# A change to a kernel

A Trainium2 kernel in Tile. Each change is traced through the code before it is run; then its result is given, and at the end why.

## The inputs

From the reference program:

~~~python
D_MODEL = 1024
BATCH = 1
SEQ = 512
DEPTH = 1
DEC_BATCH = 8
DEC_SEQ = 4
PAST_LEN = 2048
PAGE_SIZE = 128
MIX_WIDTH = D_MODEL
HEAD_DIM = 64
N_ATT_HEADS = (MIX_WIDTH // 2) // HEAD_DIM
ATT_WIDTH = N_ATT_HEADS * HEAD_DIM
N_ML_HEADS = 4
ML_WIDTH = MIX_WIDTH - ATT_WIDTH
ML_DK = ML_WIDTH // N_ML_HEADS
ML_DV = ML_DK
DILATED_PATTERNS = ((128, 1), (512, 4), (2048, 16))
MAX_WINDOW = 2048
ROPE_THETA = 10000.0
D_FF = 256 * ((8 * D_MODEL // 3 + 255) // 256)
ML_CHUNK = 128
NORM_EPS = 1e-6
IN_WIDTH = 3 * ATT_WIDTH + 4 * ML_WIDTH + 2 * N_ML_HEADS
kernel_name = "hymba_dilated_swa_mlstm_macaron_step"
_drawn_inputs = setup_inputs
def setup_inputs(seed: int = 0) -> dict:
    key = jax.random.key(seed)
    ks = jax.random.split(key, 24)
    f32 = jnp.float32
    def nrm(k, shape, scale):
        return jax.random.normal(k, shape, f32) * scale
    def gain(k, shape):
        return 1.0 + 0.02 * jax.random.normal(k, shape, f32)
    win_buf = min(MAX_WINDOW, PAST_LEN)
    return {
        'x_prompt': nrm(ks[0], (BATCH, SEQ, D_MODEL), 1.0),
        'x_sample': nrm(ks[1], (DEC_BATCH, DEC_SEQ, D_MODEL), 1.0),
        'cache_k_win': nrm(ks[2], (DEPTH, DEC_BATCH, win_buf, N_ATT_HEADS, HEAD_DIM), 1.0),
        'cache_v_win': nrm(ks[3], (DEPTH, DEC_BATCH, win_buf, N_ATT_HEADS, HEAD_DIM), 1.0),
        'state_C': nrm(ks[4], (DEPTH, DEC_BATCH, N_ML_HEADS, ML_DK, ML_DV), 0.3),
        'state_n': nrm(ks[5], (DEPTH, DEC_BATCH, N_ML_HEADS, ML_DK), 0.3),
        'state_m': jax.random.uniform(ks[6], (DEPTH, DEC_BATCH, N_ML_HEADS), f32, 0.0, 4.0),
        'ffn1_norm': gain(ks[7], (DEPTH, D_MODEL)),
        'ffn1_w_gate': nrm(ks[8], (DEPTH, D_MODEL, D_FF), D_MODEL ** -0.5),
        'ffn1_w_up': nrm(ks[9], (DEPTH, D_MODEL, D_FF), D_MODEL ** -0.5),
        'ffn1_w_down': nrm(ks[10], (DEPTH, D_FF, D_MODEL), D_FF ** -0.5),
        'mix_norm': gain(ks[11], (DEPTH, D_MODEL)),
        'w_in': nrm(ks[12], (DEPTH, D_MODEL, IN_WIDTH), D_MODEL ** -0.5),
        'q_norm': gain(ks[13], (DEPTH, HEAD_DIM)),
        'k_norm': gain(ks[14], (DEPTH, HEAD_DIM)),
        'b_igate': nrm(ks[15], (DEPTH, N_ML_HEADS), 0.1),
        'b_fgate': jnp.linspace(3.0, 6.0, N_ML_HEADS, dtype=f32)[None, :] + nrm(ks[16], (DEPTH, N_ML_HEADS), 0.1),
        'ml_out_norm': gain(ks[17], (DEPTH, N_ML_HEADS, ML_DV)),
        'w_out': nrm(ks[18], (DEPTH, MIX_WIDTH, D_MODEL), MIX_WIDTH ** -0.5),
        'ffn2_norm': gain(ks[19], (DEPTH, D_MODEL)),
        'ffn2_w_gate': nrm(ks[20], (DEPTH, D_MODEL, D_FF), D_MODEL ** -0.5),
        'ffn2_w_up': nrm(ks[21], (DEPTH, D_MODEL, D_FF), D_MODEL ** -0.5),
        'ffn2_w_down': nrm(ks[22], (DEPTH, D_FF, D_MODEL), D_FF ** -0.5),
    }
def setup_inputs(seed=0):
    import zlib
    import numpy as np
    out = dict(_drawn_inputs(seed))
    spreads = {}
    factors = {'ffn1_norm': 3.079,
     'q_norm': 26.935,
     'k_norm': 8.515,
     'b_igate': 8.0,
     'ml_out_norm': 25.181,
     'ffn2_norm': 7.66}
    for name, (base, spread) in spreads.items():
        noise = np.random.default_rng([zlib.crc32(name.encode()), seed]).standard_normal(out[name].shape)
        drawn = base * np.exp(spread * noise) if base else spread * noise
        out[name] = __import__('jax').numpy.asarray(drawn.astype(out[name].dtype))
    for name, factor in factors.items():
        out[name] = (out[name] * factor).astype(out[name].dtype)
    return out
~~~

## The kernel

This version passes the check below. Parts that the changes do not touch are left out, as marked.

~~~python
from collections import deque
from contextlib import ExitStack
import concourse.bass as bass
import concourse.tile as tile
from concourse import mybir
from concourse._compat import with_exitstack
F32 = mybir.dt.float32
F32R = mybir.dt.float32r
AF = mybir.ActivationFunctionType
OP = mybir.AluOpType
AX = mybir.AxisListType
PSUM = bass.MemoryType.PSUM
DRAM = bass.MemoryType.DRAM
P = 128
D = 1024
S = 512
B = 8
T = 4
NS = B * T
N = S + NS
HN = N // 2
KD = D // P
FF = 2816
NF = FF // P
PARTS = (0, 8, 16, NF)
PLAIN = 4
PAST = 2048
NH = 8
HD = 64
ROW = NH * HD
NM = 4
EPS = 1e-6
NEG = -1.0e30
CH = S // P
FAR = 6
NK = P + T
G = B * NH
V1 = P + 1
HB = B // 2
KS = float(P) ** -0.5
NT2 = 62
SCORE_AHEAD = 1.5
SCORE_PRIO = 1
SWITCH = 0.093
SLACK = 0.4
TABLES = {AF.Silu: 0, AF.Exp: 1, AF.Ln: 1}
class Order:
    def __init__(self):
        self.t = 0.0
        self.clock = {"act": 0.0, "dve": 0.0, "pool": 0.0, "dma": 0.0, "hw": 0.0}
        self.busy, self.warm, self.form = deque(), False, None
        self.ready, self.used = {}, {}
        self.table, self.slack = None, 0.0
        self.threads = []
        self.free = {"mm": [0.0] * 2, "aux": [0.0] * 4}
        self.port = deque(maxlen=8)
    def spawn(self, gen, prio=5, at=0.0, aux=0, cond=None):
        self.threads.append([prio, len(self.threads), at, aux, cond, gen])
        self.threads.sort(key=lambda h: h[0])
    def avail(self, kind, n):
        return n <= len(self.free[kind])
    def take(self, kind, n):
        self.free[kind].sort()
        for _ in range(n):
            self.t = max(self.t, self.free[kind].pop(0))
    def done(self, *tiles, kind="aux"):
        for p in tiles:
            self.free[kind].append(self.used[p.tensor.name][0] + 0.2)
    def runnable(self, h):
        if h[2] > self.t or (h[4] is not None and not h[4]()):
            return False
        return not h[3] or sum(f <= self.t for f in self.free["aux"]) >= h[3]
    def resume(self, h):
        self.take("aux", h[3])
        try:
            y = next(h[5])
        except StopIteration:
            self.threads.remove(h)
            return
        y = y if isinstance(y, tuple) else (y, 0)
        h[2], h[3], h[4] = y[0] + (self.slack if y[1] else 0.0), y[1], (y[2] if len(y) > 2 else None)
    def poll(self):
        again = True
        while again:
            again = False
            for h in list(self.threads):
                if h in self.threads and self.runnable(h):
                    self.resume(h)
                    again = True
                    break
    def idle(self):
        later = [h[2] for h in self.threads if h[2] > self.t] + [f for f in self.free["aux"] if f > self.t]
        assert later, "nothing left to wait for"
        self.t = min(later)
        self.poll()
    def need(self, cond):
        while not cond():
            self.poll()
            if not cond():
                self.idle()
    def finish(self):
        self.poll()
        while self.threads:
            self.idle()
    def tensor_engine(self, at, cost, form):
        if form != self.form:
            self.form, cost = form, cost + SWITCH
        while self.busy and self.busy[0][1] < at - 3.4:
            self.busy.popleft()
        load = sum(b - max(a, at - 3.4) for a, b in self.busy)
        if load < 1.0:
            self.warm = False
        elif load > 3.0:
            self.warm = True
        end = at + cost * (1 if self.warm else 2)
        if self.busy and at - self.busy[-1][1] < 0.02:
            self.busy[-1][1] = end
        else:
            self.busy.append([at, end])
        return end, end
    def R(self, *aps):
        return max(self.ready.get(a.tensor.name, (0.0, ""))[0] for a in aps) + 0.2
    def U(self, *aps):
        return max(self.used.get(a.tensor.name, (0.0, ""))[0] for a in aps) + 0.2
    def after(self, seen, aps, eng):
        t = 0.0
        for a in aps:
            end, by = seen.get(a.tensor.name, (0.0, eng))
            if by == eng == "dma" and seen is self.used:
                continue
            t = max(t, end + (0.0 if by == eng else 0.2))
        return t
    def issue(self, eng, cost, outs, ins, port=False, form=None):
        at = max(self.after(self.ready, ins, eng), self.after(self.used, outs, eng))
        if eng == "pe":
            self.t, end = self.tensor_engine(max(self.t, at), cost, form)
        elif eng == "dma":
            self.clock["hw"] = max(self.clock["hw"], at, self.t) + (0.65 if size(outs[0]) < 1024 else 0.47)
            end = self.clock[eng] = max(self.clock[eng], self.clock["hw"] + 0.65) + cost
            end += 0.77
        else:
            at = max(self.clock[eng], at, self.t)
            if port and eng == "dve":
                for a, b in self.port:
                    at = b if a <= at < b else at
            end = self.clock[eng] = at + cost
            if port and eng == "pool":
                self.port.append((at, end))
        for a in outs:
            self.ready[a.tensor.name] = (end, eng)
        for a in list(ins) + list(outs):
            if end >= self.used.get(a.tensor.name, (0.0, ""))[0]:
                self.used[a.tensor.name] = (end, eng)
def size(ap):
    n = 1
    for x in ap.shape[1:]:
        n *= x
    return n
class Engine:
    def __init__(self, order, name, raw):
        self.order, self.name, self.raw = order, name, raw
    def cost(self, op, out, ins, kw):
        n = max([size(out)] + [size(a) for a in ins])
        sbuf = all(a.space == bass.MemoryType.SB for a in [out] + ins)
        if self.name == "dma":
            b = 4 * size(out) * out.shape[0]
            return max(0.1, b / (3.6e5 if self.order.t > 15.0 else 2.7e5))
        if self.name == "act":
            func = kw.get("func")
            extra = 0.0
            if func in TABLES and TABLES[func] != self.order.table:
                self.order.table = TABLES[func]
                extra = 1.3
            extra += 0.19 if "accum_out" in kw else 0.0
            return extra + (0.18 if op == "copy" else 0.26) + n * 0.75e-3
        if self.name == "pool":
            return 0.1 + n * (2.3e-3 if op == "tensor_tensor" else 1.0e-3 if op == "memset" else 3.4e-3)
        if op == "reciprocal":
            return 0.14 + n * 8.4e-3
        if op == "tensor_tensor_scan":
            return 0.1 + n * 2.3e-3
        if op in ("tensor_scalar", "tensor_copy") and sbuf:
            return 0.15 + n * 0.55e-3
        return 0.15 + n * 1.05e-3
    def __getattr__(self, op):
        fn = getattr(self.raw, op)
        def call(*args, **kw):
            if op == "activation":
                func = args[2]
                if TABLES.get(func) == 1 and self.order.table != 1:
                    self.raw.preload_act_table_set("natural_log_exp_and_others")
            r = fn(*args, **kw)
            if op == "activation":
                kw = dict(kw, func=func)
            aps = [a for a in args if isinstance(a, bass.AP)]
            outs = [kw[k] for k in ("out", "accum_out") if k in kw]
            if "out" not in kw:
                outs.append(aps.pop(0))
            ins = aps + [v for k, v in kw.items() if isinstance(v, bass.AP) and k not in ("out", "accum_out")]
            c = self.cost(op, kw.get("out", args[0] if args else None), ins, kw)
            if op == "dma_start" and self.name == "pool":
                self.order.issue("pool", 1.0, [], ins)
                self.order.issue("dma", 0.1, outs, ins)
            else:
                port = op != "memset" and (len(ins) > 1 or op in ("tensor_scalar", "tensor_copy")) and all(
                    a.space == bass.MemoryType.SB for a in ins)
                self.order.issue(self.name, c, outs, ins, port)
            return r
        return call
@with_exitstack
def hybrid_layer_kernel(ctx: ExitStack, tc: tile.TileContext, I: dict, C: dict, O: list):
    nc = tc.nc
    (y_prompt, y_sample, k_win_p, v_win_p, k_new_s, v_new_s, C_p, n_p, m_p, C_s, n_s, m_s) = O
    I = {k: (v[0] if v.shape[0] == 1 else v) for k, v in I.items()}
    gp = ctx.enter_context(tc.tile_pool(name="glob", bufs=1))
    wp = ctx.enter_context(tc.tile_pool(name="weights", bufs=1))
    pmm = ctx.enter_context(tc.tile_pool(name="pmm", bufs=2, space=PSUM))
    pax = ctx.enter_context(tc.tile_pool(name="pax", bufs=4, space=PSUM))
    dram = ctx.enter_context(tc.tile_pool(name="scratch", bufs=1, space=DRAM))
    ctx.enter_context(tc.manual_schedule())
    od = Order()
    act, dve, pool = Engine(od, "act", nc.scalar), Engine(od, "dve", nc.vector), Engine(od, "pool", nc.gpsimd)
    dma = Engine(od, "dma", nc.sync)
    dma2 = pool
    R, U, done = od.R, od.U, od.done
    def halves(ap):
        return ap.rearrange("p (a b) -> p a b", a=2)
    def aux():
        return pax.tile([P, 512], F32, name="aux", tag="aux")
    def bc(ap, axis, n):
        a = ap.unsqueeze(axis)
        shape = list(a.shape)
        shape[axis] = n
        return a.broadcast_to(shape)
    def t2(name, shape=(P, N), dt=F32):
        return gp.tile(list(shape), dt, name=name, tag="t2", bufs=NT2)
    def small(name, shape, bufs=1):
        return gp.tile(list(shape), F32, name=name, tag=name, bufs=bufs)
    def part(n):
        return 32 if n <= 32 else 64 if n <= 64 else P
    def mm(out, lhsT, rhs, start=True, stop=True, beside=False, **kw):
        nc.tensor.matmul(out, lhsT, rhs, start=start, stop=stop, **kw)
        n = size(rhs)
        od.issue("pe", 0.05 if beside else n / (2180.0 if rhs.dtype == F32R else 595.0), [out], [lhsT, rhs],
                 False, (part(lhsT.shape[0]), part(size(lhsT))))
    def tr(out, in_, idn):
        nc.tensor.transpose(out, in_, idn)
        od.issue("pe", 0.107, [out], [in_], False, (part(in_.shape[0]), P))
    def copy(out, in_):
        (act.copy if od.clock["act"] <= od.clock["dve"] + 0.1 else dve.tensor_copy)(out, in_)
    def sub(ap, offset, dims):
        return bass.AP(tensor=ap.tensor, offset=ap.offset + offset, ap=dims)
    ident = small("ident", (P, P))
    dma.dma_start(ident, C["ident"])
# ... lines 255 to 265 left out
        def __init__(self, g0):
            self.g0 = g0
            self.x = [None] * KD
            self.begun = self.n = 0
            self.rows = False
            self.rb = None
# ... lines 272 to 314 left out
        def xs(self, k):
            return self.x[k]
    class FastNorm(Norm):
        def __init__(self, g0):
            super().__init__(g0)
            self.ops = {}
        def from_rows(self, blocks):
            self.rows = True
            ssa, ssd = small("ssa", (P, 2, 2)), small("ssd", (P, 3, 2))
            v, y, t = (small(n, (P, CH + 1)) for n in ("rsv", "rsy", "rst"))
            pool.memset(ssd, 1.0)
            for c in range(2):
                xb, xs_ = blocks[c]
# ... lines 328 to 357 left out
        def finish(self):
            yield from super().finish()
            od.spawn(self.operands(), 2, R(self.rb) - 0.2)
        def half(self, h, j):
            o = t2("xn", (P, 2, HN))
            h_ = slice(h * HN, (h + 1) * HN)
            for i in range(2):
                m = 2 * j + i
                dve.scalar_tensor_tensor(o[:, i], xT[m][:, h_], gcol[:, self.g0 + m:self.g0 + m + 1], self.rb[:, h_],
                                         op0=OP.mult, op1=OP.mult)
            return o
        def split(self, name, j, t):
            hi, lo = t2("oh", (P, 2, HN), F32R), t2("ol", (P, 2, HN), F32R)
            yield R(t) - 0.3
            act.copy(hi, t)
            yield R(hi) - 0.3
            dve.tensor_tensor(lo, t, hi.bitcast(F32), op=OP.subtract)
            self.ops[(name, j)] = (hi, lo)
# ... lines 376 to 403 left out
        def op(self, name, k):
            o = self.ops.get((name, k // 2))
            return o and (o[0][:, k % 2], o[1][:, k % 2])
    x_d = dram.tile([KD, P, N], F32, name="x_d")
    def spill():
        yield 0, 0, lambda: n2.n == KD
        od.slack = SLACK
        for m in range(KD):
            yield R(xT[m]) - 0.3
            dma.dma_start(x_d[m], xT[m])
            xT[m] = None
            yield od.t + 1.0
    def reload():
        yield 0, 0, lambda: at[0] >= first_out - 1
        od.slack = 0.0
        for m in range(KD):
            x = t2("x")
            dma.dma_start(x, x_d[m])
            xT[m] = x
            yield od.t + 1.0
    def rsqrt(y, v, t):
        act.activation(t, v, AF.Ln)
        act.activation(y, t, AF.Exp, scale=-0.5)
        act.activation(t, y, AF.Square)
        yield R(t) - 0.3
        dve.tensor_tensor(t, t, v, op=OP.mult)
        dve.tensor_scalar(t, t, -0.5, 1.5, op0=OP.mult, op1=OP.add)
        dve.tensor_tensor(y, y, t, op=OP.mult)
    class Raw:
        def __init__(self, w, r0, nk, cols, *more):
            self.w, self.cols = w, cols
            self.parts = [(r0, nk)] + list(more)
            self.nk = sum(n for _, n in self.parts)
            self.left = len(cols)
            self.t = None
        def load(self):
            self.t = wp.tile([P, 8, 256], F32, name="wraw", tag="wraw", bufs=3)
            self.load_cols()
# ... lines 442 to 454 left out
    class Job:
        def __init__(self, raw, c, xs, after, start=True, stop=True, split=None):
            self.raw, self.c, self.xs, self.after = raw, c, xs, after
            self.start, self.stop, self.custom = start, stop, split
            self.nk = raw.nk if raw else KD
            self.w = None
        def split(self):
            hi = wp.tile([P, 8, P], F32R, name="whi", tag="wsp", bufs=8)
            lo = wp.tile([P, 8, P], F32R, name="wlo", tag="wsp", bufs=8)
# ... lines 464 to 473 left out
    class Halves:
        def __init__(self, ws, r0, c0):
            self.ws, self.r0, self.c0 = ws, r0, c0
            self.left, self.t = 1, None
        def load(self):
            self.t = wp.tile([P, 8, 256], F32, name="wraw", tag="wraw", bufs=3)
            for i, w in enumerate(self.ws):
                rows = w[self.r0:self.r0 + 4 * P, self.c0:self.c0 + 2 * P]
                dma.dma_start(self.t[:, 4 * i:4 * i + 4], rows.rearrange("(k p) c -> p k c", p=P))
    class Fast:
        steps = (("b11", "a"), ("t1", "c"), ("t2", "a"), ("b22", "c"), ("t3", "a"), ("b21", "b"), ("t4", "a"))
        def __init__(self, top, low, op, post):
            self.top, self.low, self.op, self.post = top, low, op, post
            self.w = [None] * 7
        def split(self, n):
            def wtile(name, dt):
                return wp.tile([P, 8, P], dt, name=name, tag="wsp", bufs=8)
# ... lines 491 to 520 left out
            self.w[n] = (hi, lo)
    at, unit, used = [0], [0], [0]
    def run(jobs):
        raws = []
# ... lines 525 to 531 left out
        def loader():
            for n, r in enumerate(raws):
                if n >= 3:
                    old = raws[n - 3]
                    yield 0, 0, lambda: old.left == 0
                    yield U(old.t)
                if r.t is None:
                    r.load()
            yield 0
        def splitter():
            for n, j in enumerate(jobs):
# ... lines 543 to 547 left out
                else:
                    ahead = 3 if n and isinstance(jobs[n - 1], Fast) else 4
                    yield 0, 0, lambda: unit[0] >= pos[n] - ahead and (j.raw is None or j.raw.t is not None)
                    if j.raw:
                        yield R(j.raw.t) - 0.3
# ... lines 553 to 556 left out
        def slot():
            od.need(lambda: od.avail("mm", 1))
            od.take("mm", 1)
            ps = pmm.tile([P, 2, 512], F32, name="mm", tag="mm")
            od.poll()
            return ps
        def products(j, ps, ks, hs=(0, 1)):
            od.need(lambda: j.w is not None)
            hi, lo = j.w
            for k in ks:
                od.need(lambda: j.xs(k) is not None)
                xh, xl = j.xs(k)
                for a, (w, x) in enumerate(((hi, xh), (hi, xl), (lo, xh))):
                    for h in hs:
                        mm(ps[:, h, :HN], w[:, k, :], x[:, h * HN:(h + 1) * HN],
                           start=j.start and k == 0 and a == 0, stop=j.stop and k == j.nk - 1 and a == 2)
                od.poll()
        def finish(j, ps):
            if j.stop:
                od.spawn(j.after(ps[:, :, :HN], ps), 0)
                od.poll()
        kept = [None]
        def fast(j, more):
            bank = {"a": kept[0] or slot()}
            for n, (name, b) in enumerate(j.steps):
                unit[0] += n > 0
                od.need(lambda: j.w[n] is not None)
                hi, lo = j.w[n]
                if n == 1:
                    od.need(lambda: sum(f <= od.t for f in od.free["aux"]) >= 2)
                    od.take("aux", 2)
                    bank["c"] = aux(), aux()
# ... lines 589 to 603 left out
        for ks in (range(0, 4), range(4, 8)):
            for i, (j, ps) in enumerate(first):
                for k in ks:
                    products(j, ps, (k,))
                    used[0] = max(used[0], k + 1)
                    od.poll()
                if 7 in ks:
                    finish(j, ps)
                    at[0], unit[0] = i + 1, pos[i + 1]
        for i, j in enumerate(jobs[2:]):
            at[0], unit[0] = i + 2, pos[i + 2]
            if isinstance(j, Fast):
                fast(j, isinstance(jobs[i + 3], Fast))
# ... lines 617 to 634 left out
            def gate(f, zg=zg):
                def post(ps, full):
                    z = t2("zg")
                    yield 0, 0, lambda: get_norm().rb is not None
                    dve.tensor_tensor(halves(z), ps, halves(get_norm().rb), op=OP.mult)
                    done(full, kind="mm")
                    yield R(z) - 0.5
                    act.activation(z, z, AF.Silu)
                    zg[f] = z
                return post
            def hidden(f, z, hs=hs):
                yield R(z) - 0.3
                hh, hl = t2("hh", dt=F32R), t2("hl", dt=F32R)
                act.copy(hh, z)
                yield R(hh) - 0.3
                dve.tensor_tensor(hl, z, hh.bitcast(F32), op=OP.subtract)
                hs[f] = (hh, hl)
            def up(f, zg=zg, hidden=hidden):
                def post(ps, full):
                    z = t2("zu")
                    yield 0, 0, lambda: zg[f] is not None
                    dve.tensor_tensor(halves(z), ps, halves(get_norm().rb), op=OP.mult)
                    done(full, kind="mm")
                    yield R(z) - 0.3
                    dve.tensor_tensor(z, zg[f], z, op=OP.mult)
                    yield from hidden(f, z)
                return post
            def both(f, hidden=hidden):
                q, h, left = {}, [None, None], [2, 2]
                def keep(name):
                    q[name] = t2(name, (P, 2, HN))
                    return q[name]
                def gated(e, half, z, u=None):
                    act.activation(z[:, 0], z[:, 0] if u is None else u[:, 0, :HN], AF.Silu)
                    yield R(z) - 0.3
                    if h[e] is None:
                        h[e] = t2("zu")
                    o = h[e][:, half * HN:(half + 1) * HN]
                    dve.tensor_tensor(o, z[:, 1] if u is None else u[:, 1, :HN], z[:, 0], op=OP.mult)
                    left[e] -= 1
                    if not left[e]:
                        od.spawn(hidden(f + e, h[e]), 3)
# ... lines 677 to 733 left out
            def down(m, last=f1 == NF):
                def post(ps, full):
                    dve.scalar_tensor_tensor(halves(xT[m]), ps, 0.5, halves(xT[m]), op0=OP.mult, op1=OP.add)
                    done(full, kind="mm")
                    if last:
                        yield from after(m)
                    yield 0
                return post
# ... lines 742 to 792 left out
    def const(name, shape):
        t = small("c_" + name, shape)
        loads.append((t, C[name]))
        return t
# ... lines 797 to 826 left out
    def masks_in():
        yield 0, 0, lambda: at[0] >= last_fast + 2
        a = wp.tile([P, 8, P], F32, name="ca", tag="wsp", bufs=8).rearrange("p k c -> p (k c)")
        b = wp.tile([P, 4 * P + NK + 2 * FAR * 32], F32, name="cb", tag="wsp", bufs=8)
        n = 0
        for t, names in ((a, (("maskA", S), ("bmask", 2 * NS), ("caus", P), ("ones", NS))), (b, (("maskR", 4 * P + NK),))):
            n = 0
            for name, w in names:
                big[name] = t[:, n:n + w]
                dma.dma_start(big[name], C[name])
                n += w
        big["sF"] = b[:, n:].rearrange("p (g i b h) -> p g i b h", g=2, i=FAR, b=4)
    od.spawn(masks_in(), 4)
    def constants_in():
        yield 60.0
        pool.memset(ones_r, 1.0)
        for t, a in loads:
            dma.dma_start(t, a)
            yield od.t + 3.0
        yield R(grow), 1
        p = aux()
        tr(p[:, 0:32], grow, ident[0:32, 0:32])
        act.copy(gcol[:, KD:32], p[:, KD:32])
        act.activation(gcol[:, 24:28], p[:, 24:28], AF.Copy, scale=-1.0)
        done(p)
    od.spawn(constants_in(), 6)
    ev = set()
    def on(name):
        return lambda: name in ev
    tabs = {}
    def tables(i):
        cg, sg = t2("cg"), t2("sg")
        for t, n in ((cg, "cos"), (sg, "sin")):
            dma.dma_start(t, C[n])
        yield R(cg, sg)
        dve.tensor_scalar(cg, cg, gcol[:, 28 + 2 * i:29 + 2 * i], None, op0=OP.mult)
        dve.tensor_scalar(sg, sg, gcol[:, 29 + 2 * i:30 + 2 * i], None, op0=OP.mult)
        tabs[i] = (cg, sg)
    qT, kT, vT, vR = [None] * 4, [None] * 4, [None] * 4, [None] * 4
    y_d = dram.tile([4, 4, N], F32, name="y_d")
# ... lines 867 to 928 left out
    def plain(dst, j, last):
        def post(ps, full):
            yield 0, 0, lambda: rb() is not None
            v = t2("vt")
            dve.tensor_tensor(halves(v), ps, halves(rb()), op=OP.mult)
            done(full, kind="mm")
            dst[j] = v
            if j % 2:
                od.spawn(last(j // 2), 2, R(dst[j]))
        return post
    scr = {}
    RH = ROW // 2
    scr["q"] = dram.tile([NS, ROW], F32, name="q_d")
# ... lines 942 to 959 left out
    def q_done(g):
        yield from to_rows(qT, "q", g, None)
        if g:
            od.spawn(far_scores(), SCORE_PRIO, od.t + 2.5)
            od.spawn(near_scores(), SCORE_PRIO, od.t + 2.5)
# ... lines 965 to 984 left out
    def load_cache(c, b, i):
        t = t2("kv", (P, ROW))
        base = b * PAST * ROW
        if i < 3:
            dma.dma_start(t, sub(c, base + (1536 + P * i) * ROW, [[ROW, P], [1, ROW]]))
        elif i < FAR:
            dma.dma_start(t, sub(c, base + 512 * (i - 3) * ROW, [[16 * ROW, 32], [ROW, T], [1, ROW]]))
        else:
            dma.dma_start(t, sub(c, base + 1920 * ROW, [[ROW, P], [1, ROW]]))
        return t
    kc, vc = I["cache_k_win"], I["cache_v_win"]
    def far_scores():
        order = [(b, i) for b in range(B) for i in range(FAR)]
        ks, qs = {}, {}
        def fetch(b, i):
            old = list(ks.values())[-3:]
            if len(old) == 3:
                yield U(old[0]) - 0.2
            ks[(b, i)] = load_cache(kc, b, i)
            if b not in qs:
                old = list(qs.values())[-2:]
                if len(old) == 2:
                    yield U(old[0]) - 0.2
                q = qs[b] = t2("qb", (P, ROW))
                dma.dma_start(q, sub(scr["q"], b * T * ROW, [[0, 32], [ROW, T], [1, ROW]]))
        def reduce(b, i, pr):
            dve.tensor_reduce(big["sF"][:, b // 4, i, b % 4], pr.rearrange("p (h d) -> p h d", h=NH), axis=AX.X,
                              op=OP.add)
# ... lines 1013 to 1015 left out
        for n, (b, i) in enumerate(order):
            if n + 2 < len(order):
                yield from fetch(*order[n + 2])
            k, q = ks[(b, i)], qs[b]
            yield max(R(k, q) - 0.3, od.clock["pool"] - SCORE_AHEAD)
            pr = t2("pr", (P, ROW))
            pool.tensor_tensor(pr, k, q, op=OP.mult)
            pend.append((b, i, pr))
            if len(pend) > 1:
                yield max(R(pend[0][2]) - 0.3, od.clock["dve"] - SCORE_AHEAD)
                reduce(*pend.pop(0))
            if n + 1 == len(order) // 2:
# ... lines 1028 to 1034 left out
    def near_scores():
        yield 0, 0, lambda: kT[2] is not None
        qd = [t2("qd", (P, 2, B, T, NH)) for _ in range(2)]
        for t in qd:
            pool.memset(t, 0.0)
        yield R(*qd)
        for j in range(NH // 2):
# ... lines 1042 to 1045 left out
        for g in range(2):
# ... lines 1047 to 1079 left out
            dve.tensor_tensor_reduce(out=sb[:, 2 * P:], in0=p[:, 0:NK], in1=big["maskR"][:, 4 * P:], scale=1.0,
                                     scalar=-3.0e38, op0=OP.add, op1=OP.max, accum_out=mx[:, 0:1])
            done(p)
            scB[g], smx[g] = sb, mx
            ev.add(("near", g))
    def gate_split(hi, lo):
        for t in (hi, lo):
            pool.memset(t.bitcast(F32), 0.0)
        for o, i in ((0, 0), (32, 4)):
            dve.tensor_copy(hi[:, :, o:o + 4], graw[:, :, i:i + 4])
            dve.tensor_tensor(lo[:, :, o:o + 4], graw[:, :, i:i + 4], hi[:, :, o:o + 4].bitcast(F32), op=OP.subtract)
    def row(name):
        return t2(name, (NM, N))
    def four(p, n, lhsT, rhs, **kw):
        for g in range(4):
            mm(p[NS * g:NS * g + NS, 0:n], lhsT, rhs, beside=g > 0, tile_position=(0, NS * g), **kw)
    def samp(r):
        return r[:, S:N].rearrange("h (b t) -> h b t", t=T)
    uw_d = dram.tile([2, NM, N], F32, name="uw_d")
    def gates(ps, full):
# ... lines 1100 to 1107 left out
        y, w, ln = row("fy"), row("fw"), row("fl")
        dve.scalar_tensor_tensor(y, x, -1.0, x, op0=OP.mult, op1=OP.max)
        yield R(y) - 0.3
        act.activation(y, y, AF.Exp, scale=-1.0)
# ... lines 1112 to 1121 left out
        bcum, m = row("bcum"), row("mrow")
        yield od.clock['dve'] - 0.5
        for c in range(CH):
            s_ = slice(c * P, (c + 1) * P)
            dve.tensor_tensor_scan(bcum[:, s_], ones_r, lf[:, s_], 0.0, op0=OP.mult, op1=OP.add)
        yield od.clock['dve'] - 0.5
        dve.tensor_tensor_scan(m[:, 0:S], lf[:, 0:S], ig[:, 0:S], 0.0, op0=OP.add, op1=OP.max)
        yield od.clock['dve'] - 0.5
        dve.tensor_copy(samp(bcum)[:, :, 0], samp(lf)[:, :, 0])
        prev = m0
        for t in range(T):
            if t:
                dve.tensor_tensor(samp(bcum)[:, :, t], samp(bcum)[:, :, t - 1], samp(lf)[:, :, t], op=OP.add)
            dve.tensor_tensor(samp(m)[:, :, t], prev, samp(lf)[:, :, t], op=OP.add)
            dve.tensor_tensor(samp(m)[:, :, t], samp(m)[:, :, t], samp(ig)[:, :, t], op=OP.max)
            prev = samp(m)[:, :, t]
        dma2.dma_start(m_p[0].rearrange("o h -> h o"), m[:, S - 1:S])
        dma2.dma_start(m_s[0].rearrange("b h -> h b"), samp(m)[:, :, T - 1])
        st = t2("st")
        pool.memset(st, 0.0)
        yield R(st) - 0.3
        u, v, wi = row("u"), row("v"), row("wi")
# ... lines 1144 to 1170 left out
        dve.tensor_copy(colf[:, CH * 96:], pc2[:, 0:96])
        dve.tensor_scalar(cols[:, CH, 2, 0:NM], cols[:, CH, 2, 0:NM], bm4[:, 2:3], None, op0=OP.max)
        act.copy(n0.rearrange("p b h -> p (b h)"), pc2[:, 128:128 + B * NM])
        done(pc, pc2)
# ... lines 1175 to 1178 left out
    def attn_pair(j, po, qbs):
        for qb in qbs:
# ... lines 1181 to 1189 left out
            for e, p in enumerate(ps2):
                dve.tensor_tensor_reduce(out=s2[e][:, 0:w], in0=p[:, 0:w], in1=big["maskA"][:, (3 - qb) * P:], scale=1.0,
                                         scalar=-3.0e38, op0=OP.add, op1=OP.max, accum_out=mx[:, e:e + 1])
            dve.tensor_scalar(mx, mx, -0.125, None, op0=OP.mult)
            done(*ps2)
# ... lines 1195 to 1236 left out
    def sample_soft(g, out):
# ... lines 1238 to 1249 left out
        dve.tensor_tensor_reduce(out=sa, in0=pf[0], in1=big["maskR"][:, 0:S], scale=1.0, scalar=-3.0e38, op0=OP.add,
                                 op1=OP.max, accum_out=mx[:, 1:2])
        dve.tensor_tensor_reduce(out=sb[:, 0:2 * P], in0=pf[1][:, 0:2 * P],
                                 in1=bc(big["maskR"][:, 3 * P:4 * P], 1, 2), scale=1.0, scalar=-3.0e38, op0=OP.add,
                                 op1=OP.max, accum_out=mx[:, 2:3])
        done(*pf)
        nm, dn = small("snm", (P, 1), 2), small("sdn", (P, 2), 2)
        dve.tensor_reduce(nm, mx, axis=AX.X, op=OP.max)
        dve.tensor_scalar(nm, nm, -0.125, None, op0=OP.mult)
        yield R(nm) - 0.3
# ... lines 1260 to 1283 left out
        def prefetch(n):
            for g, i in [x for x in seq[n:n + 1] if x not in vts]:
                vts[(g, i)] = [load_cache(vc, 4 * g + b4, i) for b4 in range(4)]
# ... lines 1287 to 1321 left out
                mm(p2[:, j * 16:(j + 1) * 16], pmk.rearrange("p h d -> p (h d)")[:, j * P:(j + 1) * P], sel)
            act.copy(attn[:, :, 4 * g:4 * g + 4, :], p2[:, 0:64].rearrange("p (j b t) -> p j b t", j=4, b=4))
            done(p2)
        yield 0, 0, on("attention")
        for j in range(NH // 2):
            a = attn[:, j].rearrange("p b t -> p (b t)")
            xh, xl = samp_col[j]
            dve.tensor_copy(xh[:, S:N], a)
            dve.tensor_tensor(xl[:, S:N], a, xh[:, S:N].bitcast(F32), op=OP.subtract)
            mixed[j] = (xh, xl)
    H = [dict() for _ in range(NM)]
    def ml_k(h):
        def post(ps, full):
            yield 0, 0, lambda: rb() is not None
            k = H[h]["k"] = t2("mk")
            dve.scalar_tensor_tensor(halves(k), ps, KS, halves(rb()), op0=OP.mult, op1=OP.mult)
            done(full, kind="mm")
            yield R(k), 1, on("gates")
            p = aux()
            for c in range(CH):
                tr(p[:, c * P:(c + 1) * P], k[:, c * P:(c + 1) * P], ident)
            kw = t2("kw", (P, CH, P))
            dve.tensor_tensor(kw, p.rearrange("p (c d) -> p c d", c=CH), bc(cols[:, 0:CH, 1, h], 2, P), op=OP.mult)
            done(p)
            yield 0, 1
            p = aux()
            four(p, P, k[:, S:N], ident)
            kws = small("kws", (P, P), 2)
            dve.tensor_scalar(kws, p[:, 0:P], cols[:, CH, 1, h:h + 1], None, op0=OP.mult)
            done(p)
            H[h]["kw"], H[h]["kws"] = kw, kws
        return post
    def ml_v(h):
        def post(ps, full):
            yield 0, 0, lambda: rb() is not None
            vt = t2("mv")
            dve.tensor_tensor(halves(vt), ps, halves(rb()), op=OP.mult)
            done(full, kind="mm")
            vm, vs = t2("vm", (P, CH, V1)), small("vs", (P, V1), 3)
            pool.memset(vm[:, :, P:V1], 1.0)
            pool.memset(vs[:, P:V1], 1.0)
            yield R(vt), 1
            p = aux()
            for c in range(CH):
                tr(p[:, c * P:(c + 1) * P], vt[:, c * P:(c + 1) * P], ident)
            yield R(p, vm) - 0.3
            act.copy(vm[:, :, 0:P], p.rearrange("p (c d) -> p c d", c=CH))
            done(p)
            yield 0, 1
            p = aux()
            four(p, P, vt[:, S:N], ident)
            act.copy(vs[:, 0:P], p[:, 0:P])
            done(p)
            yield R(vs) - 0.3
            vb = small("vb", (P, 2, V1), 2)
            for j in range(2):
                act.activation(vb[:, j], vs, AF.Copy, scale=bm4[:, j:j + 1])
            H[h]["vm"], H[h]["vs"], H[h]["vb"] = vm, vs, vb
        return post
    def ml_q(h):
        def post(ps, full):
            yield 0, 0, lambda: rb() is not None
            q = H[h]["q"] = t2("mq")
            dve.tensor_tensor(halves(q), ps, halves(rb()), op=OP.mult)
            done(full, kind="mm")
            od.spawn(ml_head(h), 2)
            yield 0
        return post
    def ml_o(h):
        def post(ps, full):
            yield 0, 0, lambda: rb() is not None
            z = t2("mo")
            dve.tensor_tensor(halves(z), ps, halves(rb()), op=OP.mult)
            done(full, kind="mm")
            yield R(z) - 0.3
            act.activation(z, z, AF.Exp, scale=-1.0)
            yield R(z) - 0.3
            dve.tensor_scalar(z, z, 1.0e18, 1.0, op0=OP.min, op1=OP.add)
            yield R(z) - 0.3
            v = t2("ms")
            act.activation(v, z, AF.Ln)
            act.activation(v, v, AF.Exp, scale=-1.0)
# ... lines 1404 to 1408 left out
    def ml_head(h):
        d = H[h]
        yield 0, 0, on("gates")
        E, W = t2("E"), t2("W")
        dma.dma_start(E, sub(uw_d, h * N, [[0, P], [1, N]]))
        dma.dma_start(W, sub(uw_d, (NM + h) * N, [[0, P], [1, N]]))
        C0 = [t2("C0", (P, HB, V1)) for _ in range(2)]
        for i, c0 in enumerate(C0):
            dma.dma_start(c0[:, :, 0:P], I["state_C"][i * HB:(i + 1) * HB, h].rearrange("b k v -> k b v"))
        yield R(E, W) - 0.3, 0, lambda: "kws" in d and "vs" in d
        q, k, kw, kws, vm, vs, vb = (d[x] for x in ("q", "k", "kw", "kws", "vm", "vs", "vb"))
        for c in range(CH):
            s_ = slice(c * P, (c + 1) * P)
            dve.scalar_tensor_tensor(E[:, s_], E[:, s_], cols[:, c, 0, h:h + 1], big["caus"], op0=OP.add, op1=OP.add)
        dve.scalar_tensor_tensor(E[0:NS, S:N], E[0:NS, S:N], cols[0:NS, CH, 0, h:h + 1], causS, op0=OP.add, op1=OP.add)
        qw = t2("qw")
        pool.tensor_tensor(qw, q, W, op=OP.mult)
        for i, c0 in enumerate(C0):
            pool.tensor_copy(c0[:, :, P], n0[:, i * HB:(i + 1) * HB, h])
        yield R(E) - 0.3
        act.activation(E[:, 0:S], E[:, 0:S], AF.Exp)
        act.activation(E[0:NS, S:N], E[0:NS, S:N], AF.Exp)
        yield R(E) - 0.8, 2
        p, p2 = aux(), aux()
        for c in range(CH):
            s_ = slice(c * P, (c + 1) * P)
            mm(p[:, s_], k[:, s_], q[:, s_])
        mm(p2[0:NS, 0:NS], k[:, S:N], q[:, S:N])
        aT, aTs = t2("aT", (P, S)), small("aTs", (NS, NS), 2)
        dve.tensor_tensor(aT, p, E[:, 0:S], op=OP.mult)
        dve.tensor_tensor(aTs, p2[0:NS, 0:NS], E[0:NS, S:N], op=OP.mult)
        done(p, p2)
        qm = small("qm", (P, 2, NS), 2)
        pool.tensor_tensor(qm, bc(qw[:, S:N], 1, 2), big["bmask"].rearrange("p (b n) -> p b n", b=2), op=OP.mult)
        posted = []
        ss = small("ss", (P, CH + 1), 2)
        hN, hS = t2("hN", (P, CH, P)), small("hS", (P, P), 2)
        Cs = [None]
        for c0 in range(0, CH, 2):
            yield 0, 1
            pk = aux()
            for e in range(2):
                mm(pk[:, e * V1:(e + 1) * V1], kw[:, c0 + e, :], vm[:, c0 + e, :])
            yield R(pk) - 0.3
            for e in range(2):
                c = c0 + e
                o = pk[:, e * V1:(e + 1) * V1]
                cn = small("Cst", (P, V1), 5)
                if c:
                    dve.scalar_tensor_tensor(cn, Cs[-1], W[:, (c + 1) * P - 1:(c + 1) * P], o, op0=OP.mult, op1=OP.add)
                else:
                    dve.tensor_copy(cn, o)
                Cs.append(cn)
            done(pk)
        yield R(Cs[CH])
        dma.dma_start(C_p[0, 0, h], Cs[CH][:, 0:P])
        pool.tensor_copy(nP[:, h:h + 1], Cs[CH][:, P:V1])
        def post(c0, nch, p, n, out):
            dn, sq = small("dn", (P, 2), 4), small("sqj", (P, P), 2)
            r = dn[0:n, 0:nch]
            dd = p[0:n, 0:nch * V1].rearrange("p (e v) -> p e v", v=V1)[:, :, P]
            dve.tensor_scalar(r, dd, -1.0, None, op0=OP.mult)
            dve.tensor_tensor(r, r, dd, op=OP.max)
            dve.tensor_tensor(r, r, cols[0:n, c0:c0 + nch, 2, h], op=OP.max)
            dve.reciprocal(r, r)
            yield R(dn) - 0.3
            for e in range(nch):
                act.activation(out(c0 + e), p[0:n, e * V1:e * V1 + P], AF.Copy, scale=dn[0:n, e:e + 1])
            done(p)
            yield R(out(c0 + nch - 1)) - 0.3
            for e in range(nch):
                act.activation(sq[0:n], out(c0 + e), AF.Square, accum_out=ss[0:n, c0 + e:c0 + e + 1])
            posted.append(c0)
        for c0 in range(0, CH, 2):
            yield R(aT, qw, *Cs[1:]), 1
            po = aux()
            for e in range(2):
                c = c0 + e
                s_ = slice(c * P, (c + 1) * P)
                o = po[:, e * V1:(e + 1) * V1]
                mm(o, aT[:, s_], vm[:, c, :], start=True, stop=c == 0)
                if c:
                    mm(o, qw[:, s_], Cs[c], start=False, stop=True)
            od.spawn(post(c0, 2, po, P, lambda c: hN[:, c, :]), 1)
        yield R(qm, aTs, *C0), 1
        po = aux()
        four(po, V1, aTs, vs[0:NS], stop=False)
        for j in range(2):
            for g in range(4):
                mm(po[NS * g:NS * g + NS, 0:V1], qm[:, j], C0[g // 2][:, 2 * (g % 2) + j, :], start=False, stop=j == 1,
                   beside=g > 0, tile_position=(0, NS * g))
        od.spawn(post(CH, 1, po, P, lambda c: hS), 1)
# ... lines 1501 to 1505 left out
        yield from rsqrt(rs, ss, tt)
        pool.tensor_tensor(hN, hN, bc(rs[:, 0:CH], 2, P), op=OP.mult)
        dve.tensor_scalar(hS, hS, rs[:, CH:CH + 1], None, op0=OP.mult)
        pk = []
        for i, c0 in enumerate(C0):
            if len(pk) == 2 * i:
                yield R(*C0[i:]) - 0.2, 2
                pk += [aux(), aux()]
                if i == 0 and sum(f <= od.t for f in od.free["aux"]) >= 2:
                    od.take("aux", 2)
                    pk += [aux(), aux()]
                for e in range(2 * i, len(pk)):
                    r_ = slice(NS * e, NS * e + NS)
                    mm(pk[e][:, 0:2 * V1], kws[r_], vb[r_].rearrange("p b v -> p (b v)"), beside=e > 2 * i,
                       tile_position=(r_.start, 0))
            for b in range(HB):
                at_ = S + T * (HB * i + b) + T - 1
                o = pk[2 * i + b // 2]
                dve.scalar_tensor_tensor(c0[:, b], c0[:, b], W[:, at_:at_ + 1], o[:, b % 2 * V1:(b % 2 + 1) * V1],
                                         op0=OP.mult, op1=OP.add)
                if b % 2:
                    done(o)
            yield R(c0) - 0.2
            pool.tensor_copy(nS[:, i * HB:(i + 1) * HB, h], c0[:, :, P])
            dma.dma_start(C_s[0, i * HB:(i + 1) * HB, h].rearrange("b k v -> k b v"), c0[:, :, 0:P])
        hf = t2("hf")
# ... lines 1532 to 1543 left out
        yield R(hf, d["o"]) - 0.3
        (dve if h == NM - 1 else pool).tensor_tensor(hf, hf, d["o"], op=OP.mult)
        yield R(hf) - 0.3
        xh, xl = t2("mh", dt=F32R), t2("ml", dt=F32R)
# ... lines 1548 to 1553 left out
    def ml_finish():
        yield 0, 1
        pn = aux()
        tr(pn[0:NM, 0:P], nP, ident)
        tr(pn[0:B * NM, P:2 * P], nS.rearrange("p b h -> p (b h)"), ident)
        nout = small("nout", (B * NM, 2, P))
        act.copy(nout[0:NM, 0, :], pn[0:NM, 0:P])
        act.copy(nout[:, 1, :], pn[0:B * NM, P:2 * P])
        done(pn)
        dma.dma_start(n_p[0, 0], nout[0:NM, 0, :])
        dma.dma_start(n_s[0].rearrange("b h d -> (b h) d"), nout[:, 1, :])
# ... lines 1565 to 1568 left out
    def pair_jobs(c0, afters):
        r = Raw(w_in, 0, 8, [c0, c0 + P])
        return [Job(r, i, mxs, a) for i, a in enumerate(afters)]
    def q_jobs(g):
        return pair_jobs(256 * g, rope(qT, g, 0, q_done))
    def kv_jobs(g):
        return (pair_jobs(512 + 256 * g, rope(kT, g, 1, k_done))
                + pair_jobs(1024 + 256 * g, [plain(vT, 2 * g + i, v_done) for i in range(2)]))
    def ml_jobs(h):
        r1 = Raw(w_in, 0, 8, [2048 + P * h, 2560 + P * h])
        r2 = Raw(w_in, 0, 8, [1536 + P * h, 3072 + P * h])
        return [Job(r1, 0, mxs, ml_k(h)), Job(r1, 1, mxs, ml_v(h)),
                Job(r2, 0, mxs, ml_q(h)), Job(r2, 1, mxs, ml_o(h))]
    jobs.append(Job(None, 0, mxs, gates, split=gate_split))
# ... lines 1583 to 1586 left out
    def wo(m, last):
        def post(ps, full):
            yield 0, 0, lambda: xT[m] is not None
            x = xT[m]
            dve.tensor_tensor(halves(x), ps, halves(x), op=OP.add)
            done(full, kind="mm")
            if last:
                yield from n3.add(m)
            yield 0
        return post
# ... lines 1597 to 1638 left out
    jobs += ffn_jobs("ffn2", lambda: n3, store)
    def late():
        yield 0, 0, lambda: n2.rb is not None
        yield from tables(0)
        yield from tables(1)
    od.spawn(late(), 4)
    od.spawn(spill(), 3)
    od.spawn(reload(), 1)
    run(jobs)
    od.finish()
def constants():
# ... lines 1650 to 1654 left out
    pos = np.concatenate([np.arange(S), PAST + np.tile(np.arange(T), B)]).astype(f)
# ... lines 1656 to 1669 left out
    def bias(d, n):
        return np.where(n > 0, 8.0 * np.log(np.maximum(n, 1)), NEG).astype(f)
# ... lines 1672 to 1689 left out
_INS = ['x_prompt', 'x_sample', 'cache_k_win', 'cache_v_win', 'state_C', 'state_n', 'state_m', 'ffn1_norm',
        'ffn1_w_gate', 'ffn1_w_up', 'ffn1_w_down', 'mix_norm', 'w_in', 'q_norm', 'k_norm', 'b_igate', 'b_fgate',
        'ml_out_norm', 'w_out', 'ffn2_norm', 'ffn2_w_gate', 'ffn2_w_up', 'ffn2_w_down']
_OUTS = [((1, S, D), 'float32'), ((B, T, D), 'float32'),
# ... lines 1694 to 1697 left out
def kernel(**inputs):
# ... lines 1699 to 1703 left out
    nc = _bacc.Bacc("TRN2", target_bir_lowering=False, num_devices=1)
    arrays, ins, consts, outs = {}, {}, {}, []
    for name in _INS:
        a = _np.ascontiguousarray(inputs[name])
        arrays[f"in_{name}_dram"] = a
        ins[name] = nc.dram_tensor(f"in_{name}_dram", a.shape, _mybir.dt.from_np(a.dtype), kind="ExternalInput").ap()
    for name, a in constants().items():
        arrays[f"in_c_{name}_dram"] = a
        consts[name] = nc.dram_tensor(f"in_c_{name}_dram", a.shape, _mybir.dt.from_np(a.dtype), kind="ExternalInput").ap()
    for i, (shape, dtype) in enumerate(_OUTS):
        dt = _mybir.dt.from_np(_np.dtype(dtype))
        outs.append(nc.dram_tensor(f"out_{i}_dram", shape, dt, kind="ExternalOutput").ap())
    with _tile.TileContext(nc) as tc:
        hybrid_layer_kernel(tc, ins, consts, outs)
    r = _run(nc, [arrays], core_ids=[0])
    return tuple(r.results[0][f"out_{i}_dram"] for i in range(len(_OUTS)))
~~~

## The check

Each version is built for the chip and then run in the instruction-level simulator with its race detector on. The run must end, and the outputs must be finite and agree with the reference within bounds. A version can fail by a data race, a semaphore race, a deadlock, NaN or inf, wrong values, a read of memory that it has not written, or a refusal by the build. The simulator fills memory that was never written with NaN and refuses most reads of bytes that still belong to an earlier tile. Tile gives a tile its slot at its first write; tiles of one tag take their slots in the order in which the code first writes them, while other ready work may be reordered; a deadlock over slots is found when the kernel is built.

## Change 1, to the kernel above

~~~diff
--- before.py
+++ after.py
@@ -1346,7 +1346,7 @@
             yield 0, 1
             p = aux()
             four(p, P, k[:, S:N], ident)
-            kws = small("kws", (P, P), 2)
+            kws = small("kws", (P, P), 3)
             dve.tensor_scalar(kws, p[:, 0:P], cols[:, CH, 1, h:h + 1], None, op0=OP.mult)
             done(p)
             H[h]["kw"], H[h]["kws"] = kw, kws
@@ -1357,7 +1357,7 @@
             vt = t2("mv")
             dve.tensor_tensor(halves(vt), ps, halves(rb()), op=OP.mult)
             done(full, kind="mm")
-            vm, vs = t2("vm", (P, CH, V1)), small("vs", (P, V1), 3)
+            vm, vs = t2("vm", (P, CH, V1)), small("vs", (P, V1), 2)
             pool.memset(vm[:, :, P:V1], 1.0)
             pool.memset(vs[:, P:V1], 1.0)
             yield R(vt), 1
@@ -1373,7 +1373,7 @@
             act.copy(vs[:, 0:P], p[:, 0:P])
             done(p)
             yield R(vs) - 0.3
-            vb = small("vb", (P, 2, V1), 2)
+            vb = small("vb", (P, 2, V1), 3)
             for j in range(2):
                 act.activation(vb[:, j], vs, AF.Copy, scale=bm4[:, j:j + 1])
             H[h]["vm"], H[h]["vs"], H[h]["vb"] = vm, vs, vb
@@ -1453,7 +1453,7 @@
             for e in range(2):
                 c = c0 + e
                 o = pk[:, e * V1:(e + 1) * V1]
-                cn = small("Cst", (P, V1), 5)
+                cn = small("Cst", (P, V1), 3)
                 if c:
                     dve.scalar_tensor_tensor(cn, Cs[-1], W[:, (c + 1) * P - 1:(c + 1) * P], o, op0=OP.mult, op1=OP.add)
                 else:
~~~

### Trace

1. Hunks in order.
 - `kws`: tag of `[128,128]` F32 tiles (512 B a partition), 2 to 3 slots.
 - `vs`: `[128,129]` F32 (516 B), 3 to 2 slots.
 - `vb`: `[128,2,129]` F32 (1032 B), 2 to 3 slots.
 - `Cst`: `[128,129]` F32 (516 B), 5 to 3 slots.
 - No shape, index, operand, engine or PSUM tile changes.

2. Space: +512 - 516 + 1032 - 1032 = -4 bytes a partition before padding. Growth is nil, so space is not a concern.

3. `kws` and `vb` gain a slot. With four heads, the write for head 2 no longer waits for head 0; head 3 takes head 0's slot. Head 0's last readers are `mm(pk[e][:, 0:2 * V1], kws[r_], vb[r_]...)`. Before the change, head 2 had to wait for those same readers, so both hunks only loosen a wait.

4. `vs`, two slots: head 0 in slot 0, head 1 in slot 1, head 2 in slot 0, head 3 in slot 1. Head 2's first write is `pool.memset(vs[:, P:V1], 1.0)`. Does it wait on something that waits on it? Head 0's readers are the two `act.activation(vb[:, j], vs, ...)` calls and `four(po, V1, aTs, vs[0:NS], stop=False)`. The latter needs head 0's `aTs`, an aux slot and `gates`, none of which is head 2's `vs`.

5. Can that memset be written too early? The earlier code had two `vb` slots. Head 2's `vb` is written later in the same post than its `vs`, and waits for head 0's `vb[r_]` matmuls, which come after `rsqrt` and so well after `four(po, ...)`. The margin is shorter for the memset, since it precedes the `yield R(vt), 1`. The order of jobs around the gates is partly left out, so this stays a possible stall, with no cycle visible.

6. `Cst`, by hand for one head. `Cs = [None]`, then `for c0 in range(0, CH, 2)` with `for e in range(2)` makes four tiles.
 - c=0: `dve.tensor_copy(cn, o)`, Cs[1], slot 0.
 - c=1: Cs[2] from Cs[1], slot 1.
 - c=2: Cs[3] from Cs[2], slot 2.
 - c=3: Cs[4] from Cs[3], a fourth tile for three slots. It must take slot 0, after every reader of Cs[1].

7. Who reads Cs[1]? First the DVE write of Cs[2], already done. Then, in the later loop, `mm(o, qw[:, s_], Cs[c], start=False, stop=True)` at c=1. That loop opens with `yield R(aT, qw, *Cs[1:]), 1`, and before it stands `yield R(Cs[CH])`. The generator therefore writes the matmul only after it has written the producer of Cs[4]. In code order the slot is wanted before its release can exist. The old five slots held all four tiles plus one.

8. Could reordering save it? By data alone, the c=1 matmul needs `aT`, `vm`, `qw`, Cs[1] and a slot for `po`, not Cs[4]. So the data graph by itself has no cycle. However, the kernel enters `tc.manual_schedule()`, and `Order` picks the sequence on each engine. If that order holds, DVE stands at the Cs[4] write and nothing behind it on DVE can run.

9. What then must PE pass before the c=1 matmul? Other threads run at both yields, and the second also waits for a free aux slot. `pk` of c0=2 is still held, since its last reader is the blocked Cs[4] write itself. The aux tag has four slots shared with attention, sampling and other heads, many of them emptied by DVE (`done(*ps2)`, `done(*pf)`). `od.take` counts such slots free from predicted times at which Cs[4] has already ended. A `po` slot emptied by a DVE instruction behind Cs[4] closes a cycle: Cs[4] waits for the matmul, the matmul for `po`, `po` for DVE, and DVE for Cs[4].

10. Correction to a reading of step 9 as certain: the aux cycle depends on interleaving. The inversion of step 7 does not; it recurs for all four heads. A scheduler that takes instructions strictly as written stops at the first one; one that lets PE run ahead may escape.

11. Could the fault show as a race or stale data instead? Slot 0 is handed over only after release of Cs[1], with waits produced for it. The new bytes are therefore not written under a reader, and the fault would be a stop.

12. Weighing: `kws` and `vb` are looser, and `vs` has no visible cycle. `Cst` asks for four live tiles from three slots, with the reader that frees the first written after the fourth's first write. The likely first failure is a slot deadlock found at build, with some chance that run-ahead on PE resolves it.

Verdict before the run: it deadlocks (chance of passing: 22 in 100).

### Result

The version deadlocked.

~~~text
DeadlockException: Deadlock detected!
Tile Cst_7040 (needed by I-7041, InstTensorScalarPtr from kernel.py::192) is waiting for a slot of tag 'Cst' (without tag= or offset=, a tile's tag is its name) of pool 'glob' (bufs=3); all of that tag's slots are held by Cst_6954, Cst_6956, Cst_7038.
Tile aux_7079 (needed by I-7082, InstMatmult from kernel.py::247) is waiting for a slot of tag 'aux' (without tag= or offset=, a tile's tag is its name) of pool 'pax' (bufs=4); all of that tag's slots are held by aux_6669, aux_7015, aux_7032, aux_7078.
If the tiles on a line above must be live at the same time, raise bufs= for their tag or give some of them another tag.
  line 1716, in kernel: with _tile.TileContext(nc) as tc:
~~~

## Trying a fix

Steps 6 and 7 found it: Cst_7040, wanted by the DVE instruction I-7041, is the fourth tile for bufs=3, held by Cst_6954, Cst_6956, Cst_7038. The waiting aux_7079 (I-7082) fits step 9. A head needs four slots; the fifth can stay removed.

~~~diff
--- before.py
+++ after.py
@@ -1454,5 +1454,5 @@
                 c = c0 + e
                 o = pk[:, e * V1:(e + 1) * V1]
-                cn = small("Cst", (P, V1), 3)
+                cn = small("Cst", (P, V1), 4)
                 if c:
                     dve.scalar_tensor_tensor(cn, Cs[-1], W[:, (c + 1) * P - 1:(c + 1) * P], o, op0=OP.mult, op1=OP.add)
~~~

Four slots hold Cs[1] to Cs[4], so no state waits for a matmul written after it within a head. The next head reuses each slot one tile sooner than with five, so overlap between heads could block. The total rises from 4 bytes below to 512 above the passing kernel, before padding, and its spare space is not printed. The shorter `vs` ring was never reached for certain. Passing is likelier than not. Chance of passing: 77 in 100.

The patched version passed the check.

The run confirms that four `Cst` slots are enough and that the fifth can stay removed; it was not made on a chip. The patch cures the fault and gives up one of the two slots saved, 516 bytes before padding. "fits step 9" holds only for the shortage of `aux`: I-7082 comes from line 247, the transpose in `tr`, not the `po` matmul. The run tests the `kws`, `vs` and `vb` hunks only together.

## Why change 1 failed

The deciding rule comes from the message: tiles that must be live at the same time need that many slots of their tag. Before the change five slots held one head's four states with one spare, so the write of Cs[4] needed no slot whose last reader was written after it.

On a chip. The build stops while the instructions are being ordered, so no program exists and nothing reaches a chip.

The trace in hindsight. Steps 6 and 7 found the inversion: four tiles, three slots, and the freeing matmul written after the fourth write; with the order on each engine fixed (step 8), PE did not reach that matmul, since it stood ahead of it at an instruction that waited for an `aux` slot. Step 9 foresaw that `aux` would run short as well, though the waiting instruction is a transpose and not the matmul for `po`.

The first result settles the doubt of steps 8 and 10: running ahead did not escape the inversion. The patched version answers step 5: with two `vs` slots it passed, so that ring neither deadlocks nor breaks the values in this check.

To carry over. When a tag's slots are cut, count the tiles written before the first one's last reader is written, as the four `Cst` tiles here. Then check whether that reader also needs another scarce tag, such as `aux`, held by the blocked work.
